# A change to a kernel

A Trainium2 kernel in raw Bass. Each change is traced through the code before it is run; then its result is given, and at the end why.

## The inputs

From the reference program:

~~~python
D_MODEL = 1024
BATCH = 1
SEQ = 256
DEPTH = 2
SC_GROUPS = 8
SC_WIDTH = 512
SC_WIDTH_CONV = 3
CF_GROUPS = 8
CF_WIDTH = 512
CF_WIDTH_CONV = 31
EV_IN = 3 * SC_WIDTH + 2 * CF_WIDTH
EV_OUT_IN = SC_WIDTH + CF_WIDTH
LRU_HEADS = 8
LRU_WIDTH = 512
LRU_BLOCK = LRU_WIDTH // LRU_HEADS
LRU_CONV = 4
LRU_C = 8.0
DIL_PATTERNS = ((128, 1), (512, 4), (2048, 16))
N_DIL_GROUPS = len(DIL_PATTERNS)
DIL_HEADS = 4
DIL_HEAD_DIM = 64
DIL_OUT = DIL_HEADS * DIL_HEAD_DIM
DIL_QKV = N_DIL_GROUPS * DIL_OUT
ATTN_BLOCK = 128
OD_IN = 2 * LRU_WIDTH + 3 * DIL_QKV
OD_OUT_IN = LRU_WIDTH + DIL_OUT
D_FF = 2816
FFN_CONV = 3
N_EVEN = (DEPTH + 1) // 2
N_ODD = DEPTH // 2
EPS = 1e-6
MIX_WIDTH = D_MODEL
POOL_WIDTH = MIX_WIDTH // 2
POOL_WINDOWS = (2, 4, 8, 16)
POOL_GROUPS = len(POOL_WINDOWS)
POOL_GC = POOL_WIDTH // POOL_GROUPS
N_HEADS = 4
QK_NOPE = 128
QK_ROPE = 64
V_HEAD = 128
QK_HEAD = QK_NOPE + QK_ROPE
MLA_WIDTH = N_HEADS * V_HEAD
Q_LORA = 384
KV_LORA = 256
Q_BLOCK = 128
def setup_inputs(seed=0):
    out = dict(first_inputs(seed))
    for name, value in second_inputs(seed + 1).items():
        if name != "x":
            out[name + "_2"] = value
    return out
def setup_inputs(seed=0):
    import zlib
    import numpy as np
    out = dict(_drawn_inputs(seed))
    spreads = {}
    factors = {'ev_cf_conv_b': 4.728,
     'ev_cf_ln_b': 8.0,
     'od_lru_conv_b': 3.863,
     'od_lru_ba': 32.679,
     'od_lru_bx': 8.0,
     'od_q_norm_g': 8.0,
     'od_k_norm_g': 8.0,
     'ffn_conv_b': 8.0,
     'ada_b_2': 6.86,
     'ffn1_norm_2': 8.0,
     'mix_norm_2': 6.043,
     'pool_scale_2': 6.293,
     'q_a_norm_2': 8.0,
     'kv_a_norm_2': 8.0,
     'ffn2_norm_2': 8.0}
    for name, (base, spread) in spreads.items():
        noise = np.random.default_rng([zlib.crc32(name.encode()), seed]).standard_normal(out[name].shape)
        drawn = base * np.exp(spread * noise) if base else spread * noise
        out[name] = __import__('jax').numpy.asarray(drawn.astype(out[name].dtype))
    for name, factor in factors.items():
        out[name] = (out[name] * factor).astype(out[name].dtype)
    return out
~~~

## The kernel

This version passes the check below. Parts that the changes do not touch are left out, as marked.

~~~python
from contextlib import ExitStack
import concourse.bass as bass
from concourse import mybir
F32 = mybir.dt.float32
F32R = mybir.dt.float32r
BF16 = mybir.dt.bfloat16
I32 = mybir.dt.int32
ALU = mybir.AluOpType
ACT = mybir.ActivationFunctionType
AX = mybir.AxisListType
P = 128
D = 1024
S = 256
KD = D // P
# ... lines 15 to 19 left out
NB = S // P
RAW = 3
SPL = 3
UNIT = 2048
ADA_RING = 4
N_ADA = 18
# ... lines 26 to 30 left out
def param_rows():
    r = []
    for l in range(2):
        r.append((f"mixn{l}", "mix_norm_g", (l,), 8))
        r.append((f"ffnn{l}", "ffn_norm_g", (l,), 8))
    r.append(("scw", "ev_sc_conv_w", (0,), 12))
    r.append(("cfb", "ev_cf_conv_b", (0,), 4))
    r.append(("lng", "ev_cf_ln_g", (0,), 4))
    r.append(("lnb", "ev_cf_ln_b", (0,), 4))
    r.append(("lcw", "od_lru_conv_w", (0,), 16))
    r.append(("lcb", "od_lru_conv_b", (0,), 4))
    r.append(("lba", "od_lru_ba", (0,), 4))
    r.append(("lbx", "od_lru_bx", (0,), 4))
    r.append(("lam", "od_lru_lam", (0,), 4))
    r.append(("c", "c_2", (), 8))
    r.append(("qng", "od_q_norm_g", (0,), 1))
    r.append(("kng", "od_k_norm_g", (0,), 1))
    r.append(("cfw", "ev_cf_conv_w", (0,), 124))
    for l in range(2):
        r.append((f"fcw{l}", "ffn_conv_w", (l,), 66))
        r.append((f"fcb{l}", "ffn_conv_b", (l,), 22))
    for l in range(2):
        r.append((f"adab{l}", "ada_b_2", (l,), 72))
    for l in range(2):
        r.append((f"n1{l}", "ffn1_norm_2", (l,), 8))
        r.append((f"n2{l}", "mix_norm_2", (l,), 8))
        r.append((f"n3{l}", "ffn2_norm_2", (l,), 8))
        r.append((f"ps{l}", "pool_scale_2", (l,), 4))
        r.append((f"qa{l}", "q_a_norm_2", (l,), 3))
        r.append((f"kva{l}", "kv_a_norm_2", (l,), 2))
    r.append(("fin", "final_norm_2", (), 8))
    return r
# ... lines 63 to 74 left out
        free[g] -= e[3]
    return cols, len(free), [P - f for f in free]
PCOL, NPG, PG_ROWS = place_params()
# ... lines 78 to 89 stand in the diff
    def put(name, v):
        a, n = CONST[name]
        c[:v.shape[0], a:a + n] = v.reshape(v.shape[0], n)
    put("ident", np.eye(P, dtype=np.float32))
    q = np.arange(P)[:, None]
    k = np.arange(2 * P)[None, :]
# ... lines 96 to 116 left out
    for g in range(4):
        w = 2 ** (g + 1)
        e[:, g] = (w / np.minimum(np.arange(16) + 1, w)).astype(np.float32)
    put("edge", e)
    inv = (np.float32(1.0) / np.power(np.float32(10000.0), np.arange(0, 64, 2, dtype=np.float32) / np.float32(64))).astype(np.float32)
    put("freq", np.tile(inv, 4)[:, None])
    pk = np.zeros((P, 7), np.float32)
# ... lines 124 to 130 stand in the diff
        self.eng, self.sem, self.n = eng, sem, 0
    def mark(self, ins):
        ins.then_inc(self.sem, 1)
        self.n += 1
        return self.n
    def wait(self, n):
        self.eng.wait_ge(self.sem, n)
    def link(self, ins):
        self.wait(self.mark(ins))
# ... lines 140 to 147 left out
U0, NUNITS = stream()
FFNS = ["ffn0", "ffn1", "fa0", "fb0", "fa1", "fb1"]
UNIT_SIZE = {}
for _l in range(2):
    UNIT_SIZE[U0[f"w_in{_l}"] + 2] = KD * 192
    UNIT_SIZE[U0[f"q_b{_l}"]] = UNIT_SIZE[U0[f"q_b{_l}"] + 1] = 3 * 384
for _i in range(4):
    UNIT_SIZE[U0["od_out"] + _i] = 6 * 256
EV_ORDER = [6, 8, 7, 9, 0, 1, 2, 3, 4, 5]
EV_BANK = {3: 6, 4: 0, 5: 1, 6: 4, 7: 5, 8: 2, 9: 3}
OD_ORDER = list(range(13))
W_ORDER = [2, 3, 4, 0, 1]
FILL, _n = {}, 0
for _name, _k in ([("mix0", 4), ("y_ev", 4), ("ffn0", 4), ("mix1", 4), ("y_od", 3), ("ffn1", 4)]
                  + [(f"{_s}{_l}", _k) for _l in range(2) for _s, _k in
                     (("fa", 4), ("w", 4), ("cqn", 1), ("yw", 4), ("fb", 4))]):
    FILL[_name] = _n
    _n += _k
NORMS = ["mix0", "ffn0", "mix1", "ffn1", "fa0", "w0", "fb0", "fa1", "w1", "fb1", "final"]
# ... lines 167 to 176 left out
N_PAR = len(param_rows()) + 2
# ... lines 178 to 187 left out
def build(nc, A, const, out):
    ctx = ExitStack()
    with ctx:
        def sb(name, shape, dt=F32):
            return ctx.enter_context(nc.sbuf_tensor(name, shape, dt))
        def sem(name):
            return ctx.enter_context(nc.semaphore(name))
        raw = sb("raw", [P, RAW, UNIT])
# ... lines 196 to 198 left out
        X = sb("X", [P, KD, S])
        HP = sb("HP", [P, KD, 2, S], F32R)
        HH, HL = HP[:, :, 0, :], HP[:, :, 1, :]
        T = sb("T", [P, KD, S])
        Z = sb("Z", [P, 6720])
        WK = sb("WK", [P, 4608])
        FX = sb("FX", [P, KD * RW], F32R)
        XH = FX[:].rearrange("p (k s) -> p k s", s=RW)
        XL = sb("XL", [P, KD, S], F32R)
        FP = [FX[:, KD * RW - 1024:], FX[:, 0:1024]]
# ... lines 209 to 214 stand in the diff
        PR = sb("PR", [P, (NPG - 1) * P + PG_ROWS[-1]])
        MOD = sb("MOD", [P, N_ADA * KD])
        CN = sb("CN", [P, NCONST])
        GM = sb("GM", [P, 6, KD])
        HG = sb("HG", [P, 4, KD])
        CA = sb("CA", [P, KD])
        SM = sb("SM", [P, 48])
        COS = sb("COS", [P, S])
        SIN = sb("SIN", [P, S])
        RT = sb("RT", [P, 512])
# ... lines 225 to 229 left out
        def bank(i, a=0, n=512, rows=slice(0, P)):
            return PS[rows, i, a:a + n]
        def banks(i, n):
            return PS[:, i:i + n, :].rearrange("p b c -> p (b c)")
        def cn(name, rows=P):
            a, n = CONST[name]
            return CN[0:rows, a:a + n]
        def pc(name, i=0, n=1):
            return PR[:, PCOL[name] + i:PCOL[name] + i + n]
        def cols(t, a, n, w=S):
            return t[:, a:a + n * w].rearrange("p (t s) -> p t s", s=w)
        def pairs(ap, w=S):
            return ap.rearrange("p (t s) -> p t s", s=w)
# ... lines 243 to 248 stand in the diff
        split_done = sem("split_done")
        w_used = sem("w_used")
        ada_in = [sem(f"ada_in{i}") for i in range(ADA_RING)]
        ada_sum = sem("ada_sum")
        ada_used = sem("ada_used")
        ada_out = sem("ada_out")
        ada_rows, ada_taken = sem("ada_rows"), sem("ada_taken")
        aux_in = [sem(f"aux_in{i}") for i in range(3)]
        dv, av = sem("dv"), sem("av")
        x_ready = sem("x_ready")
        sq_ready = sem("sq_ready")
        stat, root = sem("stat"), sem("root")
        t_ready = sem("t_ready")
        hh_ready, h_ready = sem("hh_ready"), sem("h_ready")
        hr_ready, lr_ready = sem("hr_ready"), sem("lr_ready")
        acc = sem("acc")
        g_copy, g_sum = sem("g_copy"), sem("g_sum")
        u_copy, u_sum = sem("u_copy"), sem("u_sum")
        g_first = sem("g_first")
        g_tap = sem("g_tap")
        g_act = sem("g_act")
        f_ready = sem("f_ready")
        fh_ready, fl_ready = sem("fh_ready"), sem("fl_ready")
        z_out = sem("z_out")
        o_done = sem("o_done")
        events = {}
        def ev(name):
            if name not in events:
                events[name] = sem("ev_" + name)
            return events[name]
# ... lines 279 to 324 left out
        def parts_of(n):
            c = UNIT_SIZE.get(n, UNIT)
            src = raw[:, n % RAW, 0:c]
            if n - U0["q_b0"] not in (0, 1) and n - U0["q_b1"] not in (0, 1):
                return [(lambda w: w[:, n % SPL, 0:c], src)]
            src = src.rearrange("p (k h c) -> p k h c", k=3, h=2)
            def place(a, m):
                return lambda w: w[:, n % SPL, 0:c].rearrange("p (k n) -> p k n", k=3)[:, :, a:a + 2 * m].rearrange(
                    "p k (h c) -> p k h c", h=2)
            return [(place(0, HN), src[:, :, :, 0:HN]), (place(2 * HN, HR), src[:, :, :, HN:HN + HR])]
# ... lines 335 to 342 stand in the diff
                slot = raw[:, n % RAW, 0:UNIT_SIZE.get(n, UNIT)]
                sp.dma_start(view(slot), src).then_inc(raw_in[n % RAW], 16)
            def load_in(n0, w, order, width):
                w = w.rearrange("(k p) n -> p k n", p=P)
                k = w.shape[1]
                for i, pair in enumerate(order):
                    c = min(256, width - 256 * pair)
                    load(n0 + i, w[:, :, 256 * pair:256 * pair + c], lambda s: s.rearrange("p (k n) -> p k n", k=k))
            aw = A["ada_w_2"].rearrange("l (k p) n -> p l k n", p=P)
            def load_ada(step):
                g, k = divmod(step, KD)
                if step >= ADA_RING:
                    sp.wait_ge(ada_sum, step - ADA_RING + 1)
                l, v = divmod(g, N_ADA // 2)
                sp.dma_start(ada[:, step % ADA_RING], aw[:, l, k, v * D:(v + 1) * D]).then_inc(ada_in[step % ADA_RING], 16)
            def load_ffn(name, gate, up, down):
# ... lines 359 to 371 left out
                for j in range(NFB):
# ... lines 373 to 377 left out
                        tall(n0 + 4 + 3 * j, j)
                        ada_part(j, 2, 3)
# ... lines 380 to 386 stand in the diff
            load_in(U0["od_out"], A["od_w_out"][0], range(4), D)
            load_ffn("ffn1", A["ffn_w_gate"][1], A["ffn_w_up"][1], A["ffn_w_down"][1])
            for l in range(2):
                load_ffn(f"fa{l}", A["ffn1_w_gate_2"][l], A["ffn1_w_up_2"][l], A["ffn1_w_down_2"][l])
                load_in(U0[f"w_in{l}"], A["w_in_2"][l], W_ORDER, 1216)
                wq = A["w_q_b_2"][l].rearrange("(k p) n -> p k n", p=P)
# ... lines 393 to 399 left out
            for b in range(NB):
                sp.wait_ge(ev("o_sb"), 2 * (b + 1))
                sp.dma_start(out[0].rearrange("(b p) d -> b p d", p=P)[b],
                             Z[:, b * D:(b + 1) * D]).then_inc(o_done, 16)
            sp.wait_ge(o_done, 16 * NB)
        @block.gpsimd
        def _(pool):
# ... lines 407 to 410 left out
            for h in range(8):
                for W, src in ((PW, A["od_lru_wa"]), (PX, A["od_lru_wx"])):
                    s = 64 * (h % 2)
                    pool.dma_start(W[s:s + 64, h // 2, s:s + 64], src[0, h]).then_inc(aux_in[0], 16)
            pool.wait_ge(ev("lru_gates"), 4)
            pool.dma_start(PW[:], A["pool_w_2"][0].rearrange("g c d -> c g d")).then_inc(aux_in[1], 16)
            pool.wait_ge(ev("pool_full"), 1)
            pool.dma_start(PW[:], A["pool_w_2"][1].rearrange("g c d -> c g d")).then_inc(aux_in[2], 16)
        @block.tensor
        def _(pe):
            mm = pe.matmul
            H, F = (HH, HL), (FH, FL)
            def raw_unit(n, dst, shift, first=None, between=None, narrow=P):
                w = weights(n, KD)
                rows = (P, narrow)
                width = RW if shift else S
                v = 4 * NORMS.index(first) if first else 0
                for m in range(2):
                    if m and first in ADA_GAP and first[0] == "f":
                        pe.wait_ge(ada_taken, list(ADA_GAP).index(first) + 1)
# ... lines 431 to 474 left out
            def spin(n, bk=5):
                for _ in range(n):
                    mm(pairs(bank(bk), P), lhsT=ZB[:], rhs=over(ZB[:], 4), start=True, stop=True)
# ... lines 478 to 497 left out
            def norm(name):
                v = NORMS.index(name)
                for t in range(KD):
                    if t % 2 == 0:
                        pe.wait_ge(sq_ready, 4 * v + t // 2 + 1)
                    last = mm(bank(7, 0, S), lhsT=cn("ones"), rhs=cols(WK, 0, KD)[:, t, :],
                              start=t == 0, stop=t == KD - 1)
                last.then_inc(stat, 1)
# ... lines 506 to 563 left out
            def attend(st, l, rounds):
# ... lines 565 to 588 left out
                def values(r):
# ... lines 590 to 593 left out
                    for dst, chain in rd["values"]:
                        for i, (v, c) in enumerate(chain):
                            last = mm(dst, lhsT=v, rhs=WK[:, rd["PT"] + c * P:rd["PT"] + (c + 1) * P],
                                      start=i == 0, stop=i == len(chain) - 1)
# ... lines 598 to 618 stand in the diff
                if u >= 4:
                    pe.wait_ge(z_out, (u - 2) // 2)
                project(U0["ev_in"] + u, EV_BANK[u], fill="mix0" if u == 3 else None)
            pe.wait_ge(ev("g_tanh"), 2)
            spin(112, 6)
            pe.wait_ge(ev("cf_conv"), 4)
            for t in range(4):
                last = mm(bank(7, 0, S), lhsT=cn("ones"), rhs=cols(Z, 1144, 4)[:, t, :], start=t == 0, stop=t == 3)
            last.then_inc(ev("ln_sum"), 1)
            spin(12, 6)
            pe.wait_ge(ev("ln_sq"), 1)
            for t in range(4):
                last = mm(bank(7, 0, S), lhsT=cn("ones"), rhs=cols(WK, 0, 4)[:, t, :], start=t == 0, stop=t == 3)
            last.then_inc(ev("ln_var"), 1)
            spin(20, 6)
            for u in range(4):
                project(U0["ev_out"] + u, u, fill="y_ev" if u == 0 else None)
            ffn(0, "ffn0")
            def qk_stat(i):
                pe.wait_ge(z_out, 9 + 4 + i + 1)
                if i:
                    pe.wait_ge(ev("qk_root"), i)
                mm(bank(7), lhsT=cn("headones"), rhs=WK[:, (i % 2) * 512:(i % 2 + 1) * 512],
                   start=True, stop=True).then_inc(ev("qk_stat"), 1)
            first_units(U0["od_in"], "mix1")
            for u in range(3, 13):
                pe.wait_ge(z_out, 9 + {3: 1, 4: 1, 5: 3, 6: 3}.get(u, u - 3))
# ... lines 646 to 648 left out
                if u in (3, 4):
                    pe.wait_ge(aux_in[0], 16 * 16)
                    for t in (2 * u - 6, 2 * u - 5):
                        pe.wait_ge(ev("lru_xc"), t + 1)
                        if t >= 2:
                            pe.wait_ge(ev("lru_tanh"), t - 1)
# ... lines 655 to 659 left out
                if 5 <= u <= 10:
                    if u in (6, 10):
                        pe.wait_ge(ev("lru_tanh"), 4)
# ... lines 663 to 668 left out
            pe.wait_ge(z_out, 22)
# ... lines 670 to 686 left out
            for l in range(2):
# ... lines 688 to 692 left out
                for u in range(3, 5):
# ... lines 694 to 696 left out
                    if u == 3:
                        pe.wait_ge(ev("mq_sq"), 3 * l + 3)
                        for a, c, k in ((0, 0, 3), (3, S, 2)):
                            for t in range(k):
                                last = mm(bank(7, c, S), lhsT=cn("ones"), rhs=cols(WK, 0, 5)[:, a + t, :],
# ... lines 702 to 708 stand in the diff
                        pe.wait_ge(h_ready, FILL[f"cqn{l}"] + 1)
                    hq = lambda p, k: H[p][:, k, :]
                    if i == 1:
                        pe.wait_ge(ada_taken, list(ADA_GAP).index(f"w{l}") + 1)
# ... lines 713 to 761 left out
            for b in range(NB):
                for h in range(2):
                    for t in range(4):
                        if b == 0:
                            pe.wait_ge(t_ready, 4 * NORMS.index("final") + (4 * h + t) // 2 + 1)
                        last = pe.transpose(bank(2 * b + h, t * P, P), T[:, 4 * h + t, b * P:(b + 1) * P], cn("ident"))
                    last.then_inc(ev("out_turned"), 1)
# ... lines 769 to 789 stand in the diff
                act.wait_ge(raw_in[n % RAW], 16 * (n // RAW + 1) + 16 * (6 // RAW) * off)
                if n >= SPL:
                    act.wait_ge(w_used, n - SPL + 1 + 6 * off)
                for dst, src in parts_of(n):
                    last = A_(dst(wh), src, ACT.Copy)
                last.then_inc(hi_done, 1)
            def raw(name, c, gain, shift=None, after=None):
                act.wait_ge(x_ready, 4 * NORMS.index(name) + c + 1)
                if after is not None and c == 2:
                    act.wait_ge(w_used, after)
                if gain is not None:
                    if shift is not None and c in (0, 2):
                        A_(XH[:, 2 * c:2 * c + 4, S:RW], SH[:, shift, 2 * c:2 * c + 4, :], ACT.Copy)
                    for t in (2 * c, 2 * c + 1):
                        last = A_(XH[:, t, 0:S], X[:, t, :], ACT.Copy, scale=gain(t))
                    last.then_inc(hr_ready, 1)
                for i in {0: (0,), 1: (1,), 2: (), 3: (2, 3)}[c]:
                    A_(cols(WK, 0, KD)[:, 2 * i:2 * i + 2, :], X[:, 2 * i:2 * i + 2, :], ACT.Square).then_inc(sq_ready, 1)
            def ada_take(name, bk):
                act.wait_ge(ada_rows, list(ADA_GAP).index(name) + 1)
                A_(AR[0:4, :].rearrange("p (h c) -> p h c", h=2), PS[0:4, bk:bk + 2, :], ACT.Copy).then_inc(ada_taken, 1)
            def norm(name, shift=None, deferred=None):
                v = NORMS.index(name)
                if deferred is not None:
                    hi(deferred)
                act.wait_ge(stat, v + 1)
                A_(RT[:, 0:S], bank(7, 0, S), ACT.Sqrt, scale=1.0 / D, bias=cn("eps")).then_inc(root, 1)
                def half(i):
                    for c in (i, i + 1):
                        act.wait_ge(t_ready, 4 * v + c + 1)
                        if shift is None:
                            A_(HH[:, 2 * c:2 * c + 2, :], T[:, 2 * c:2 * c + 2, :], ACT.Copy).then_inc(hh_ready, 1)
                        else:
                            for t in (2 * c, 2 * c + 1):
                                last = A_(HH[:, t, :], T[:, t, :], ACT.Identity, bias=MOD[:, shift + t:shift + t + 1])
                            last.then_inc(hh_ready, 1)
                return lambda: half(0), lambda: half(2)
            def fill(chunks, ready):
                for c in range(chunks):
                    ready(c)
                    A_(HH[:, 2 * c:2 * c + 2, :], T[:, 2 * c:2 * c + 2, :], ACT.Copy).then_inc(hh_ready, 1)
# ... lines 831 to 837 left out
            def ffn(f, chain):
                n0, fb, conv = U0[FFNS[f]], f * NFB, f < 2
                def part(j, par, ng, nu, nd, off=0, mid=None):
# ... lines 841 to 849 left out
                    if conv:
                        act.wait_ge(g_sum, j + (fb + 1))
                        for m in range(2):
                            c = PCOL[f"fcw{f}"] + 2 * 22 + m
                            b = PCOL[f"fcb{f}"] + m
                            last = A_(C[:, m * S:(m + 1) * S], E[:, m * S:(m + 1) * S], ACT.Identity,
                                      scale=PR[:, bass.ds(2 * j + c, 1)], bias=PR[:, bass.ds(2 * j + b, 1)])
# ... lines 857 to 862 left out
                    if start and not conv:
                        for m in range(2):
                            last = A_(C[:, m * S:(m + 1) * S], C[:, m * S:(m + 1) * S], ACT.Silu,
                                      bias=BI[:, 4 * j + m:4 * j + m + 1])
                        last.then_inc(g_act, 1)
                    else:
                        A_(C, C, ACT.Silu).then_inc(g_act, 1)
# ... lines 870 to 872 left out
                    if not start:
                        A_(pairs(G), PS[:, 6:8, S:], ACT.Copy).then_inc(u_copy, 1)
# ... lines 875 to 878 left out
                    if isinstance(j, int) and j == 0:
                        A_(TF[0], pairs(G), ACT.Copy).then_inc(fh_ready, 1)
                    else:
                        A_(FP[par][:, 0:512], G, ACT.Copy).then_inc(fh_ready, 1)
# ... lines 883 to 893 left out
            def softmax(st, l, rounds):
# ... lines 895 to 904 left out
                def turned(r):
# ... lines 906 to 908 left out
                        act.wait_ge(ev(st + "_o"), l * R + r)
                    n = rd["w"] * len(rd["heads"])
# ... lines 911 to 926 stand in the diff
            for u in range(8):
                act.wait_ge(w_used, n0 + u + 1)
                if u == 1:
                    second()
                if u < 3:
                    hi(n0 + u + 3)
                if u == 1:
                    act.wait_ge(z_out, 2)
                    A_(WK[:, 0:512], WK[:, 0:512], ACT.Tanh, scale=0.5).then_inc(ev("g_tanh"), 1)
# ... lines 936 to 938 left out
                elif u == 3:
                    act.wait_ge(z_out, 3)
                    A_(WK[:, 512:1024], b, ACT.Tanh, scale=0.5).then_inc(ev("g_tanh"), 1)
                elif u < 6:
                    A_(Z[:, EV["B"] + 512 * (u - 4):][:, 0:512], b, ACT.Copy).then_inc(z_out, 1)
                else:
                    A_(Z[:, EV["C"] + 512 * (u - 6):][:, 0:512], b, ACT.Copy).then_inc(z_out, 1)
                if u >= 3:
# ... lines 947 to 956 stand in the diff
                   bias=pc("lnb", t)).then_inc(ev("y_cf"), 1)
            def ready(c):
# ... lines 959 to 963 left out
            def lam_exp():
                act.wait_ge(ev("lam_abs"), 1)
                A_(SM[:, 32:36], SM[:, 32:36], ACT.Exp, scale=-1.0).then_inc(ev("lam_exp"), 1)
# ... lines 967 to 970 left out
            first, second = norm("mix1", deferred=U0["od_in"] + 2)
            n0 = U0["od_in"]
            def lru_tanh(t):
                act.wait_ge(ev("lru_gates"), t + 1)
                b = 4 + t % 2
                A_(T[:, 4 + t, :], bank(b, 0, S), ACT.Tanh, scale=0.5, bias=SM[:, t:t + 1])
                A_(WK[:, 1024 + t * S:1024 + (t + 1) * S], bank(b, S, S), ACT.Tanh, scale=0.5,
                   bias=SM[:, 4 + t:5 + t]).then_inc(ev("lru_tanh"), 1)
            def lru_decay(t):
                act.wait_ge(ev("lru_tanh"), t + 1)
                A_(T[:, 4 + t, :], T[:, 4 + t, :], ACT.Tanh, scale=SM[:, 8 + t:9 + t],
                   bias=SM[:, 8 + t:9 + t]).then_inc(ev("lru_decay"), 1)
            for u in range(13):
# ... lines 984 to 989 left out
                elif u == 2:
                    act.wait_ge(z_out, 12)
                    A_(Z[:, OD["G"]:OD["G"] + 512], Z[:, OD["G"]:OD["G"] + 512], ACT.Gelu_apprx_tanh)
                elif u < 4:
                    A_(Z[:, OD["G"] + 512 * (u - 2):][:, 0:512], b, ACT.Gelu_apprx_tanh).then_inc(z_out, 1)
                elif u < 10:
# ... lines 996 to 998 left out
                    A_(Z[:, OD["Q"] + 512 * i:][:, 0:512], b, ACT.Copy).then_inc(ev("qk_out"), 1)
                    if i >= 2:
                        act.wait_ge(ev("qk_stat"), i - 1)
                    A_(WK[:, (i % 2) * 512:(i % 2 + 1) * 512], b, ACT.Square).then_inc(z_out, 1)
                else:
# ... lines 1004 to 1013 stand in the diff
                    act.wait_ge(ev("lru_decay"), 4)
                    A_(WK[:, 2048:3072], T[:, 4:8, :].rearrange("p t s -> p (t s)"), ACT.Sqrt).then_inc(ev("lru_sqrt"), 1)
                if 5 <= u <= 10:
# ... lines 1017 to 1020 left out
                    A_(RT[:], bank(7), ACT.Sqrt, bias=cn("eps")).then_inc(ev("qk_root"), 1)
            rounds = dilated_rounds()
            exps, turned = softmax("dil", 0, rounds)
            def taken(r):
# ... lines 1025 to 1028 left out
                A_(T[:, 4 + t:4 + t + n, rd["b"] * P:(rd["b"] + 1) * P],
                   PS[:, 7, t * P:(t + n) * P].rearrange("p (t s) -> p t s", s=P), ACT.Copy).then_inc(ev("dil_taken"), 1)
# ... lines 1031 to 1047 left out
            for l in range(2):
# ... lines 1049 to 1057 left out
                first, second = norm(f"w{l}", shift=m0 + 24, deferred=U0[f"w_in{l}"] + 2)
                n0 = U0[f"w_in{l}"]
                for u in range(5):
# ... lines 1061 to 1071 left out
                    elif u == 2:
                        act.wait_ge(ev("mq_raw"), 3 * l + 3)
                        z = Z[:, ML["C"] + 1024:][:, 0:S]
                        A_(z, z, ACT.Identity, bias=BI[:, 4:5]).then_inc(ev("mq_out"), 1)
                        act.wait_ge(ev("mq_out"), 3 * l + 3)
                        A_(WK[:, 1024:1280], z, ACT.Square).then_inc(ev("mq_sq"), 1)
                        z = Z[0:64, ML["KX"]:ML["KX"] + S]
                        A_(z, z, ACT.Identity, bias=BI[0:64, 5:6])
# ... lines 1080 to 1091 stand in the diff
                A_(Z[:, ML["QN"]:ML["QN"] + 512], bank(0), ACT.Copy).then_inc(ev("q_out"), 1)
                hi(nq + 3)
                act.wait_ge(w_used, nq + 2)
                A_(Z[:, ML["QN"] + 512:ML["QN"] + 1024], bank(2), ACT.Copy).then_inc(ev("q_out"), 1)
                A_(Z[:, ML["QR"]:ML["QR"] + 512], bank(1), ACT.Copy).then_inc(ev("q_out"), 1)
                hi(nq + 4)
                act.wait_ge(w_used, nq + 3)
                for b in range(NB):
                    A_(Z[:, ML["V"] + 512 * b:][:, 0:512], bank(5 + 2 * b), ACT.Copy).then_inc(ev("v_out"), 1)
# ... lines 1101 to 1103 left out
                def taken(r):
                    rd = rounds[r]
                    act.wait_ge(ev("mla_o"), 2 * l + r + 1)
                    A_(T[:, 4:8, r * P:(r + 1) * P], pairs(bank(rd["o"]), P), ACT.Copy).then_inc(ev("mla_taken"), 1)
# ... lines 1108 to 1124 left out
            for b in range(NB):
                act.wait_ge(ev("out_turned"), 2 * b + 1)
                A_(Z[:, b * D:b * D + 512], bank(2 * b), ACT.Copy).then_inc(ev("o_sb"), 1)
                act.wait_ge(ev("out_turned"), 2 * b + 2)
                A_(Z[:, b * D + 512:(b + 1) * D], bank(2 * b + 1), ACT.Copy).then_inc(ev("o_sb"), 1)
        @block.vector
        def _(dve):
            own = Steps(dve, dv)
            tt, ts, stt = dve.tensor_tensor, dve.tensor_scalar, dve.scalar_tensor_tensor
            def lo(n, off=0):
                if n >= NUNITS:
                    return
                dve.wait_ge(hi_done, n + 1 + 6 * off)
                for dst, src in parts_of(n):
                    last = tt(dst(wl), src, dst(wh).bitcast(F32), ALU.subtract)
                last.then_inc(split_done, 1)
            def ada_read(name, bk=6):
                at, n = ADA[name], ADA_GAP[name]
                dve.wait_ge(ada_used, list(ADA_GAP).index(name) + 1)
                m = MOD[:, KD * at:KD * (at + n)].rearrange("p (v t) -> p v t", t=KD)
                tt(m, bank(bk, 0, 4 * KD).rearrange("p (t v) -> p v t", v=4)[:, 0:n, :], m, ALU.add).then_inc(ada_out, n)
# ... lines 1146 to 1152 left out
            def norm(name, gain, shift=None, deferred=None, before=None):
                v = NORMS.index(name)
                if name != "final":
                    raw_lo(name, 3, gain)
                if before is not None:
                    lo(before)
                if deferred is not None:
                    lo(deferred)
                dve.wait_ge(root, v + 1)
                own.link(dve.reciprocal(RS[:, 0:S], RT[:, 0:S]))
                def chunk(c):
                    dve.wait_ge(x_ready, 4 * v + c + 1)
                    for t in (2 * c, 2 * c + 1):
                        last = stt(T[:, t, :], X[:, t, :], gain(t), RS[:, 0:S], ALU.mult, ALU.mult)
                    last.then_inc(t_ready, 1)
                def rest(c):
                    dve.wait_ge(hh_ready, FILL[name] + c + 1)
                    dve.wait_ge(t_ready, 4 * v + c + 1)
                    if shift is None:
                        tt(HL[:, 2 * c:2 * c + 2, :], T[:, 2 * c:2 * c + 2, :], HH[:, 2 * c:2 * c + 2, :].bitcast(F32),
                           ALU.subtract).then_inc(h_ready, 1)
                    else:
                        for t in (2 * c, 2 * c + 1):
                            last = stt(HL[:, t, :], T[:, t, :], MOD[:, shift + t:shift + t + 1],
                                       HH[:, t, :].bitcast(F32), ALU.add, ALU.subtract)
                        last.then_inc(h_ready, 1)
                if name == "final":
                    for c in range(4):
                        chunk(c)
                    return
                def half(c):
                    chunk(c)
                    chunk(c + 1)
                    rest(c)
                    rest(c + 1)
                return lambda: half(0), lambda: half(2)
# ... lines 1189 to 1310 left out
            def attention(st, l, rounds):
                R = len(rounds)
                def masked(r):
# ... lines 1314 to 1321 left out
                    if st == "dil":
                        m = mask[:, :, P:2 * P] if rd["b"] == 0 else mask
                        kk = m.shape[2]
                        if rd["b"] == 0:
                            shape = lambda a: a.rearrange("p (h g k) -> p h g k", h=n, k=kk)
                            m = m.unsqueeze(1).to_broadcast([P, n, 3, kk])
                        else:
                            shape = lambda a: a.rearrange("p (h k) -> p h k", h=n)
# ... lines 1330 to 1338 left out
                    ts(SM[:, c + 4:c + 4 + n], SM[:, c:c + n], -rd["scale"], None, ALU.mult).then_inc(ev(st + "_max"), 1)
# ... lines 1340 to 1348 left out
                        s = WK[:, rd["S"] + i * w:rd["S"] + (i + 1) * w]
                        last = ts(s, s, SM[:, c + 12 + i:c + 13 + i], None, ALU.mult)
                    last.then_inc(ev(st + "_probs"), 1)
# ... lines 1352 to 1360 stand in the diff
            own.link(dve.tensor_copy(ang, RS[:, S:2 * S].bitcast(I32)))
            own.link(ts(ang, ang, cn("freq"), None, ALU.mult))
# ... lines 1363 to 1365 left out
            src = ang
            for part in two_pi_parts():
                own.link(stt(r, k, -part, src, ALU.mult, ALU.add))
                src = r
            r2 = WK[:, 3840:4096]
            own.link(ts(r2, r, TWO_PI / 4, None, ALU.add))
            own.link(ts(k, r2, TWO_PI / 2, -TWO_PI, ALU.is_gt, ALU.mult))
            own.link(tt(r2, r2, k, ALU.add))
# ... lines 1374 to 1391 stand in the diff
                own.link(stt(GM[:, 3 * l + i, :], MOD[:, m + 8:m + 16], 1.0, pc(f"n{i + 1}{l}", 0, KD), ALU.add, ALU.mult))
            def half_cols(l, i):
                m = 72 * l + 48 * i
                own.link(ts(HG[:, 2 * l + i, :], MOD[:, m + 16:m + 24], 0.5, None, ALU.mult))
            def shift_cols(l, i):
                m = MOD[:, 72 * l + 24 * i:72 * l + 24 * i + 8]
# ... lines 1398 to 1404 left out
            for u, dst in enumerate((Z[:, EV["A"]:EV["A"] + 512], WK[:, 0:512], Z[:, EV["A"] + 512:EV["A"] + 1024])):
                dve.wait_ge(w_used, n0 + u + 1)
                b = (0, 4, 2)[u]
                tt(pairs(dst), PS[:, b:b + 2, 0:S], over(RS[:, 0:S], 2), ALU.mult).then_inc(z_out, 1)
                if u == 0:
                    first()
                    lo(n0 + 3)
# ... lines 1412 to 1417 stand in the diff
                dve.wait_ge(z_out, 1 + 2 * i)
                g = WK[:, 512 * i:512 * (i + 1)]
                own.link(ts(g, g, 0.5, 0.5, ALU.mult, ALU.add))
                own.mark(tt(U[:, 2 * i:2 * i + 2, 30:], pairs(g), pairs(Z[:, EV["A"] + 512 * i:][:, 0:512]), ALU.mult))
# ... lines 1422 to 1440 left out
            for i in range(2):
                tt(SP_[:, 2 * i:2 * i + 2, 2:], pairs(bank(2 + i)), pairs(Z[:, EV["C"] + 512 * i:][:, 0:512]),
                   ALU.mult).then_inc(z_out, 1)
            dve.wait_ge(z_out, 9)
# ... lines 1445 to 1471 left out
            def lru_cols():
# ... lines 1473 to 1495 left out
            first, second = norm("mix1", mixn1, deferred=U0["od_in"] + 2, before=U0["od_in"] + 1)
# ... lines 1497 to 1589 left out
            for l in range(2):
# ... lines 1591 to 1602 left out
                first, second = norm(f"w{l}", gain(1), shift=m0 + 24, deferred=U0[f"w_in{l}"] + 2, before=U0[f"w_in{l}"] + 1)
                n0 = U0[f"w_in{l}"]
                for u in range(3):
                    dve.wait_ge(w_used, n0 + u + 1)
                    b = (5, 0, 2)[u]
                    if u < 2:
                        tt(pairs(Z[:, ML["C"] + 512 * u:][:, 0:512]), PS[:, b:b + 2, 0:S], over(RS[:, 0:S], 2), ALU.mult)
                        dve.tensor_reduce(BI[:, 2 * u:2 * u + 2], PS[:, b:b + 2, S:RW], AX.X, ALU.add).then_inc(ev("mq_raw"), 1)
                    else:
# ... lines 1612 to 1614 left out
                        dve.tensor_reduce(BI[0:64, 5:6], PS[0:64, 3, S:RW], AX.X, ALU.add).then_inc(ev("mq_raw"), 1)
# ... lines 1616 to 1622 left out
                for u in range(1, 4):
                    lo(n0 + u + 3)
                dve.wait_ge(ev("mq_root"), l + 1)
                own.link(dve.reciprocal(RS[:], RT[:]))
                ZC = cols(Z, ML["C"], 5)
# ... lines 1628 to 1637 stand in the diff
                for g in range(4):
                    d = 2 ** g
                    a = 2 ** (g + 1) - 1
                    own.link(tt(dst[:, g:, a:], src[:, g:, a:], src[:, g:, a - d:16 + S - d], ALU.add))
                    src, dst, other = dst, other, dst
# ... lines 1643 to 1663 left out
                dve.wait_ge(ev("tables"), 2)
# ... lines 1665 to 1717 left out
~~~

## The check

Each version is built for the chip and then run in the instruction-level simulator with its race detector on. The run must end, and the outputs must be finite and agree with the reference within bounds. A version can fail by a data race, a semaphore race, a deadlock, NaN or inf, wrong values, a read of memory that it has not written, or a refusal by the build. The simulator fills memory that was never written with NaN and refuses most reads of bytes that still belong to an earlier tile.

## Change 1, to the kernel above

~~~diff
--- before.py
+++ after.py
@@ -78,12 +78,13 @@
 CONST = {}
 def const_layout():
     at = 0
-    for name, n in (("ident", P), ("mask", 3 * 2 * P), ("ones", P), ("headones", P), ("rot", P), ("cmask", 2 * P),
-                    ("krdup", P), ("krrot", P), ("pick", 7), ("edge", 4 * 16), ("freq", 1), ("eps", 1), ("one", 1)):
+    for name, n in (("ident", P), ("ones", P), ("freq", 1), ("eps", 1), ("mask", 3 * 2 * P), ("headones", P), ("rot", P),
+                    ("cmask", 2 * P), ("krdup", P), ("krrot", P), ("pick", 7), ("edge", 4 * 16)):
         CONST[name] = (at, n)
         at += n
     return at
 NCONST = const_layout()
+NFIRST = 2 * P + 2
 def constants():
     import numpy as np
     c = np.zeros((P, NCONST), np.float32)
@@ -124,7 +125,6 @@
     pk[:, 3] = 1.0
     put("pick", pk)
     put("eps", np.full((P, 1), EPS, np.float32))
-    put("one", np.ones((P, 1), np.float32))
     return c
 class Steps:
     def __init__(self, eng, sem):
@@ -209,6 +209,7 @@
         FH = [f[:, 0:512].rearrange("p (k s) -> p k s", s=S) for f in FP]
         FL = [f[:, 512:1024].rearrange("p (k s) -> p k s", s=S) for f in FP]
         TF = sb("FH0", [P, 2, S], F32R)[:], sb("FL0", [P, 2, S], F32R)[:]
+        G0 = sb("G0", [P, KD])
         SH = sb("SH", [P, 6, KD, 2], F32R)
         BI = sb("BI", [P, 8])
         AR = sb("AR", [P, D])
@@ -243,6 +244,7 @@
         def over(ap, n):
             return ap.unsqueeze(1).to_broadcast([ap.shape[0], n, ap.shape[1]])
         mask = cn("mask").rearrange("p (g k) -> p g k", g=3)
+        mixn_in, const2_in = sem("mixn_in"), sem("const2_in")
         x_in, const_in, par_in, pos_in = sem("x_in"), sem("const_in"), sem("par_in"), sem("pos_in")
         raw_in = [sem(f"raw_in{i}") for i in range(RAW)]
         hi_done = sem("hi_done")
@@ -335,8 +337,9 @@
         block = ctx.enter_context(nc.Block())
         @block.sync
         def _(sp):
-            sp.dma_start(Z[:, 0:2048].rearrange("p (b d) -> p b d", b=NB),
-                         A["x"][0].rearrange("(b p) d -> p b d", p=P)).then_inc(x_in, 16)
+            for h in range(2):
+                sp.dma_start(Z[:, 0:2048].rearrange("p (b d) -> p b d", b=NB)[:, :, 512 * h:512 * h + 512],
+                             A["x"][0].rearrange("(b p) d -> p b d", p=P)[:, :, 512 * h:512 * h + 512]).then_inc(x_in, 16)
             def load(n, src, view, off=0):
                 if n >= RAW:
                     sp.wait_ge(split_done, n - RAW + 1 + 6 * off)
@@ -380,7 +383,23 @@
                     else:
                         ada_part(j, 0, 1, 2, 3)
                         tall(n0 + 32, j)
-            load_in(U0["ev_in"], A["ev_w_in"][0], EV_ORDER, 2560)
+            w = A["ev_w_in"][0]
+            load_in(U0["ev_in"], w, EV_ORDER[:3], 2560)
+            sp.dma_start(CN[:, NFIRST:], const[:, NFIRST:]).then_inc(const2_in, 16)
+            for name, src, index, rows in param_rows():
+                g, r = divmod(PCOL[name], P)
+                v = A[src]
+                for i in index:
+                    v = v[i]
+                dst = AR[r:r + rows, g * P:(g + 1) * P]
+                if name in ("qng", "kng"):
+                    for h in range(2):
+                        sp.dma_start(dst[:, 64 * h:64 * h + 64], v.unsqueeze(0)).then_inc(par_in, 16)
+                    continue
+                if len(v.shape) == 2:
+                    v = v.rearrange("k c -> (k c)")
+                sp.dma_start(dst, v.rearrange("(t p) -> t p", p=P)).then_inc(par_in, 16)
+            load_in(U0["ev_in"] + 3, w, EV_ORDER[3:], 2560)
             load_in(U0["ev_out"], A["ev_w_out"][0], range(4), D)
             load_ffn("ffn0", A["ffn_w_gate"][0], A["ffn_w_up"][0], A["ffn_w_down"][0])
             load_in(U0["od_in"], A["od_w_in"][0], OD_ORDER, 3328)
@@ -598,21 +617,28 @@
                     last.then_inc(ev(st + "_o"), 1)
                 return scores, turn, values
             pe.wait_ge(const_in, 16)
-            pe.wait_ge(x_in, 16)
+            pe.wait_ge(mixn_in, 16)
+            pe.transpose(bank(4, 0, KD), AR[0:KD, 640:768], cn("ident")[0:KD, 0:KD]).then_inc(ev("mixn_turned"), 1)
             for i in range(4):
+                pe.wait_ge(x_in, 16 * (i // 2 + 1))
                 for m in range(2):
                     for b in range(NB):
                         last = pe.transpose(bank(i, m * S + b * P, P), Z[:, b * D + (2 * i + m) * P:][:, 0:P], cn("ident"))
                 last.then_inc(ev("x_turned"), 1)
-            pe.wait_ge(par_in, 16 * N_PAR)
-            for g in range(NPG):
-                r = PG_ROWS[g]
-                last = pe.transpose(bank(4 + g // 4, (g % 4) * P, r), WK[0:r, g * P:(g + 1) * P], cn("ident")[0:r, 0:r])
-            last.then_inc(ev("par_turned"), 1)
             pe.wait_ge(ev("zeros"), 1)
+            def turn_params():
+                pe.wait_ge(const2_in, 16)
+                pe.wait_ge(par_in, 16 * N_PAR)
+                for g in range(NPG):
+                    r = PG_ROWS[g]
+                    last = pe.transpose(bank(2 + g // 4, (g % 4) * P, r), AR[0:r, g * P:(g + 1) * P], cn("ident")[0:r, 0:r])
+                last.then_inc(ev("par_turned"), 1)
             def first_units(n0, name):
                 raw_unit(n0, 0, False, first=name, between=lambda: norm(name))
                 raw_unit(n0 + 1, 4, False)
+                if name == "mix0":
+                    turn_params()
+                    pe.wait_ge(ev("par_out"), NPG)
                 raw_unit(n0 + 2, 2, False)
             first_units(U0["ev_in"], "mix0")
             for u in range(3, 10):
@@ -702,7 +728,6 @@
                                           start=t == 0, stop=t == k - 1)
                         last.then_inc(ev("mq_stat"), 1)
                 ada_sum_rows(f"w{l}", 2)
-                spin(26, 1)
                 for i in range(2):
                     w = weights(U0[f"q_b{l}"] + i, 3)
                     if i == 0:
@@ -769,21 +794,9 @@
         @block.scalar
         def _(act):
             A_ = act.activation
-            act.dma_start(CN[:], const).then_inc(const_in, 16)
+            act.dma_start(CN[:, 0:NFIRST], const[:, 0:NFIRST]).then_inc(const_in, 16)
+            act.dma_start(AR[0:KD, 640:768], A["mix_norm_g"][0].rearrange("(t p) -> t p", p=P)).then_inc(mixn_in, 16)
             act.dma_start(RS[:, S:2 * S].bitcast(I32), A["positions_2"].to_broadcast([P, S])).then_inc(pos_in, 16)
-            for name, src, index, rows in param_rows():
-                g, r = divmod(PCOL[name], P)
-                v = A[src]
-                for i in index:
-                    v = v[i]
-                dst = WK[r:r + rows, g * P:(g + 1) * P]
-                if name in ("qng", "kng"):
-                    for h in range(2):
-                        act.dma_start(dst[:, 64 * h:64 * h + 64], v.unsqueeze(0)).then_inc(par_in, 16)
-                    continue
-                if len(v.shape) == 2:
-                    v = v.rearrange("k c -> (k c)")
-                act.dma_start(dst, v.rearrange("(t p) -> t p", p=P)).then_inc(par_in, 16)
             def hi(n, off=0):
                 if n >= NUNITS:
                     return
@@ -911,16 +924,13 @@
                     A_(WK[:, rd["PT"]:rd["PT"] + n], banks(rd["pt"], rd["ns"])[:, 0:n],
                        ACT.Copy).then_inc(ev(st + "_turned"), 1)
                 return exps, turned
-            for n in range(3):
-                hi(n)
-            act.wait_ge(ev("angles"), 2)
-            A_(SIN[:], WK[:, 3584:3840], ACT.Sin).then_inc(ev("tables"), 1)
-            A_(COS[:], WK[:, 3840:4096], ACT.Sin).then_inc(ev("tables"), 1)
-            act.wait_ge(ev("par_out"), NPG)
-            A_(CA[:], pc("c", 0, 8), ACT.Silu).then_inc(ev("silu_c"), 1)
+            act.wait_ge(ev("mixn_out"), 1)
             act.wait_ge(const_in, 16)
+            hi(0)
             for c in range(4):
-                raw("mix0", c, lambda t: pc("mixn0", t))
+                raw("mix0", c, lambda t: G0[:, t:t + 1])
+            hi(1)
+            hi(2)
             first, second = norm("mix0")
             first()
             n0 = U0["ev_in"]
@@ -947,10 +957,15 @@
                     hi(n0 + u + 3)
             hi(n0 + 11)
             hi(n0 + 12)
+            act.wait_ge(ev("angles"), 2)
+            A_(SIN[:], WK[:, 3584:3840], ACT.Sin).then_inc(ev("tables"), 1)
+            A_(COS[:], WK[:, 3840:4096], ACT.Sin).then_inc(ev("tables"), 1)
             act.wait_ge(ev("ln_diff"), 1)
             A_(WK[:, 0:1024], Z[:, EV["A"]:EV["A"] + 1024], ACT.Square).then_inc(ev("ln_sq"), 1)
             act.wait_ge(ev("ln_var"), 1)
             A_(RT[:, 0:S], bank(7, 0, S), ACT.Sqrt, scale=1.0 / CF, bias=cn("eps")).then_inc(ev("ln_root"), 1)
+            act.wait_ge(ev("par_out"), NPG)
+            A_(CA[:], pc("c", 0, 8), ACT.Silu).then_inc(ev("silu_c"), 1)
             act.wait_ge(ev("ln_normed"), 1)
             for t in range(4):
                 A_(T[:, 4 + t, :], cols(Z, EV["A"], 4)[:, t, :], ACT.Silu, scale=pc("lng", t),
@@ -1004,10 +1019,11 @@
                     A_(cols(Z, OD["V"], 2, QKV)[:, :, 256 * (u - 10):256 * (u - 9)], pairs(b),
                        ACT.Copy).then_inc(z_out, 1)
                 hi(n0 + u + 3)
+                if u in (3, 4):
+                    act.wait_ge(ev("lru_cols"), 1)
+                    for t in (2 * u - 6, 2 * u - 5):
+                        lru_tanh(t)
                 if u == 4:
-                    act.wait_ge(ev("lru_cols"), 1)
-                    for t in range(4):
-                        lru_tanh(t)
                     for t in range(4):
                         lru_decay(t)
                 if u == 5:
@@ -1080,12 +1096,15 @@
                     else:
                         A_(cols(Z, ML["U"], 4, 16 + S)[:, 2 * (u - 3):2 * (u - 2), 16:], pairs(b),
                            ACT.Copy).then_inc(ev("pool_in"), 1)
+                    if u == 4:
+                        act.wait_ge(ev("mq_normed"), 5 * l + 5)
+                        A_(HH[:, 0:5, :], pairs(Z[:, 0:1280]), ACT.Copy).then_inc(hh_ready, 1)
                     hi(n0 + u + 3)
-                act.wait_ge(ev("mq_stat"), l + 1)
-                A_(RT[:, 0:S], bank(7, 0, S), ACT.Sqrt, scale=1.0 / 384, bias=cn("eps"))
-                A_(RT[:, S:2 * S], bank(7, S, S), ACT.Sqrt, scale=1.0 / 256, bias=cn("eps")).then_inc(ev("mq_root"), 1)
-                act.wait_ge(ev("mq_normed"), 5 * l + 5)
-                A_(HH[:, 0:5, :], pairs(Z[:, 0:1280]), ACT.Copy).then_inc(hh_ready, 1)
+                    if u == 3:
+                        act.wait_ge(ev("mq_stat"), l + 1)
+                        A_(RT[:, 0:S], bank(7, 0, S), ACT.Sqrt, scale=1.0 / 384, bias=cn("eps"))
+                        A_(RT[:, S:2 * S], bank(7, S, S), ACT.Sqrt, scale=1.0 / 256,
+                           bias=cn("eps")).then_inc(ev("mq_root"), 1)
                 nq = U0[f"q_b{l}"]
                 ada_take(f"w{l}", 2)
                 act.wait_ge(w_used, nq + 1)
@@ -1352,9 +1371,6 @@
                 return masked, probs
             dve.memset(SM[:, 15:16], 0.0).then_inc(f_ready, 1)
             dve.memset(SM[:, 14:15], 0.0).then_inc(fl_ready, 1)
-            for i in range(4):
-                dve.wait_ge(ev("x_turned"), i + 1)
-                dve.tensor_copy(X[:, 2 * i:2 * i + 2, :], pairs(bank(i))).then_inc(x_ready, 1)
             dve.wait_ge(pos_in, 16)
             dve.wait_ge(const_in, 16)
             ang, k, r = WK[:, 3072:3328], WK[:, 3328:3584], WK[:, 3584:3840]
@@ -1374,18 +1390,18 @@
             top = 3.1415925
             ts(r, r, top, -top, ALU.min, ALU.max).then_inc(ev("angles"), 1)
             ts(r2, r2, top, -top, ALU.min, ALU.max).then_inc(ev("angles"), 1)
-            dve.wait_ge(ev("par_turned"), 1)
-            for g in range(NPG):
-                dve.tensor_copy(PR[:, g * P:g * P + PG_ROWS[g]],
-                                bank(4 + g // 4, (g % 4) * P, PG_ROWS[g])).then_inc(ev("par_out"), 1)
-            dve.wait_ge(ev("par_out"), NPG)
-            for l in range(2):
-                own.mark(dve.tensor_copy(MOD[:, 72 * l:72 * l + 72], pc(f"adab{l}", 0, 72)))
-            for n in range(3):
-                lo(n)
-            mixn0 = lambda t: pc("mixn0", t)
+            dve.wait_ge(ev("mixn_turned"), 1)
+            dve.tensor_copy(G0[:], bank(4, 0, KD)).then_inc(ev("mixn_out"), 1)
+            for i in range(4):
+                dve.wait_ge(ev("x_turned"), i + 1)
+                dve.tensor_copy(X[:, 2 * i:2 * i + 2, :], pairs(bank(i))).then_inc(x_ready, 1)
+            dve.wait_ge(ev("mixn_out"), 1)
+            lo(0)
+            mixn0 = lambda t: G0[:, t:t + 1]
             for c in range(3):
                 raw_lo("mix0", c, mixn0)
+            lo(1)
+            lo(2)
             first, second = norm("mix0", mixn0)
             def gain_cols(l, i):
                 m = 72 * l + 24 * i
@@ -1412,6 +1428,13 @@
                 if u == 1:
                     second()
                     lo(n0 + 4)
+                    dve.wait_ge(ev("par_turned"), 1)
+                    for g in range(NPG):
+                        dve.tensor_copy(PR[:, g * P:g * P + PG_ROWS[g]],
+                                        bank(2 + g // 4, (g % 4) * P, PG_ROWS[g])).then_inc(ev("par_out"), 1)
+                    dve.wait_ge(ev("par_out"), NPG)
+                    for l in range(2):
+                        own.mark(dve.tensor_copy(MOD[:, 72 * l:72 * l + 72], pc(f"adab{l}", 0, 72)))
             for i in range(2):
                 lo(n0 + 5 + i)
                 dve.wait_ge(ev("g_tanh"), 1 + i)
@@ -1628,10 +1651,10 @@
                 for t in range(5):
                     c, g = (0, pc(f"qa{l}", t)) if t < 3 else (S, pc(f"kva{l}", t - 3))
                     stt(ZC[:, t, :], ZC[:, t, :], g, RS[:, c:c + S], ALU.mult, ALU.mult).then_inc(ev("mq_normed"), 1)
-                lo(n0 + 7)
                 dve.wait_ge(hh_ready, FILL[f"cqn{l}"] + 1)
                 dve.wait_ge(ev("mq_normed"), 5 * l + 5)
                 tt(HL[:, 0:5, :], pairs(Z[:, 0:1280]), HH[:, 0:5, :].bitcast(F32), ALU.subtract).then_inc(h_ready, 1)
+                lo(n0 + 7)
                 dve.wait_ge(ev("pool_in"), 2 * l + 2)
                 WA, WB = cols(WK, 0, 4, 16 + S), cols(WK, 1088, 4, 16 + S)
                 src, dst, other = UP, WA, WB
~~~

### Trace

**Step 1. Hunks in order.**
1. `CONST` reordered: ident, ones, freq, eps come first; "one" dropped; `NFIRST = 2*P+2`.
2. `put("one", ...)` removed.
3. New SBUF buffer `G0` [P, 8].
4. New semaphores `mixn_in`, `const2_in`.
5. SP: the load of x splits in two DMAs, both incrementing `x_in`.
6. SP: three `ev_in` units, then the CN tail, then the parameter rows into `AR`, then the remaining units.
7. PE: mixn transpose into bank 4; `x_in` waited on per i; parameter transposes move to banks 2 and 3 between units 1 and 2.
8. PE: `spin(26, 1)` removed.
9. ACT: CN head and mixn DMAs; parameter DMAs removed.
10. ACT start: tables and silu removed; `raw` takes its gain from `G0`.
11. ACT: tables and silu reappear around the layer norm.
12. ACT: `lru_tanh` split over u = 3 and 4.
13. ACT: the `mq_root` and HH work moves into the u loop.
14. DVE: copies of x placed after the angles; G0 copy; parameter copies move to u == 1; `lo(n0 + 7)` moves later.

**Step 2. Constant layout.** ident is 0..127, ones 128..255, freq 256, eps 257, so 258 = `NFIRST`, and the two DMAs tile CN exactly. The first part holds everything used early: `cn("ident")` and `cn("ones")` on PE after `const_in`, `cn("freq")` on DVE after `const_in`, `cn("eps")` on ACT after its `act.wait_ge(const_in, 16)`. Does anyone read the tail before it lands? PE waits `const2_in` in `turn_params`, DVE waits `par_turned`, and ACT waits `par_out`, all before the mask, headones or edge readers that are printed. This closes. A use of `cn("one")` in an omitted line cannot be excluded, but no printed line has one.

**Step 3. Parameter rows in AR.** The rows total 616, which fits five groups of 128, or 640 columns, if packing gives NPG = 5 (the placement is partly omitted). The mixn block at 640:768 then lies outside them, and AR has 1024 columns. `par_in` receives one increment per row entry plus one extra for qng and one for kng, which is `N_PAR`. The wait is for the full total, `16 * N_PAR`, so shared increments do no harm there. The later AR writer is `ada_take`, behind `ada_rows` from PE, and PE issues the printed AR reads earlier in its program. No fault is visible.

**Step 4. x load.** The new lines are

`for h in range(2): sp.dma_start(Z...[:, :, 512*h:512*h+512], ...).then_inc(x_in, 16)`

and, on PE, `pe.wait_ge(x_in, 16 * (i // 2 + 1))`. For i = 0 and 1 the threshold is 16 and the reads are Z columns b*1024 + 0..511, the h = 0 half. For i = 2 and 3 the threshold is 32 and the reads are the h = 1 half.

Nothing stands between the two `dma_start` calls on SP, so both are in flight at once. Can `x_in >= 16` be met with the h = 0 half incomplete? The Trainium skill, in its DMA page, says a DMA's 16 is made of separate increments from engines that finish independently, and that with two DMAs in flight on one semaphore the first one's threshold can be passed by the second's early completions. The rows here are 128 partitions, so k = 16 and each DMA posts sixteen +1 writes. For example, 15 from h = 0 and 1 from h = 1 make 16 while eight partitions of the first half may still be missing. The same page says completion is not FIFO per issuing engine, so both being on the SP queue does not close it.

The earlier version had one DMA and a wait of 16, the complete total. Does any other wait cover h = 0 before the reads at i = 0? PE has waited `const_in` and `mixn_in`, which concern ACT's DMAs, and nothing orders those after x. The suspicion stays open: the wait at 16 can be satisfied by different increments, and the transposes at i = 0 and 1 are not ordered after the DMA writing their bytes.

**Step 5. Other shared DMA semaphores, for contrast.** `raw_in[n % RAW]` is one semaphore per slot, and a reload waits `split_done` first. `o_done` and `par_in` are waited on at totals, and `aux_in[0]` at 16*16, also a total. `const2_in` and `mixn_in` have one DMA each. Only `x_in` has an intermediate threshold with two DMAs in flight.

**Step 6. PSUM banks at the start.** mixn goes to bank 4, and DVE copies it to `G0` before its first copy of x. Unit 1 later writes bank 4, behind `hr_ready`, which follows ACT's reading of `G0` after `mixn_out`. `turn_params` writes banks 2 and 3 after units 0 and 1, whose operands need all four `x_ready`, so the copies of banks 2 and 3 are over. Unit 2 writes banks 2 and 3 after `par_out` reaches NPG. These are ordered.

**Step 7. Deadlock at the start.** ACT does `hi(0)`, then raw c = 0..3. DVE gives `x_ready` 1..4, then `lo(0)`, `raw_lo` 0..2, `lo(1)`, `lo(2)`. PE needs `split_done` 1 and 2 for units 0 and 1, and then waits `par_in`, which SP issued before load 3 and which needs nothing. At u = 1 DVE runs `second()` and `lo(4)`. `lo(4)` needs ACT's `hi(4)`, which needs load 4 (`split_done` 2) and `w_used` 2, both already available after unit 1. Then DVE waits `par_turned`, which PE posts after unit 1. Unit 2 then proceeds. There is no cycle.

**Step 8. Later moves.** ACT at u = 3 issues `hi(n0 + 6)` before waiting `mq_stat`; DVE's `lo` calls up to n0 + 6 therefore finish before its `mq_root` wait. At u = 4 ACT waits `mq_normed`, which DVE supplies after `mq_root`. `lo(n0 + 7)` now follows the HL subtraction, matching `hi(n0 + 7)` following the HH copy. For `lru_tanh`, PE posts gates t = 0, 1 at u = 3 and t = 2, 3 at u = 4, and ACT consumes them in that order; PE's wait `lru_tanh >= t - 1` is met by u = 3's calls. No cycle shows in the printed lines. The tables now read WK 3584..4095 after the even input units; printed writers there use WK 0..2047, while omitted DVE lines are unknown.

**Step 9. Weighing.** The count of `x_in` is the sole fault found: a threshold of 16 fed by two unordered DMAs of 16 each. It exists statically on the first PE wait for x, so a race detector should meet it at the very start. It is chiefly a semaphore race; the unordered read of Z is its consequence. The residual doubt is whether the detector treats two DMAs from one issuing queue as ordered. The forecast is a semaphore race on `x_in`.

Verdict before the run: it fails with a semaphore race (chance of passing: 20 in 100).

### Result

The version failed with a semaphore race.

~~~text
SemaphoreRace: PE (I-917) waits for semaphore $102 x_in >= 16, which can be met by SP (I-52) (incremented it to 16) and also by SP (I-53) (incremented it to 32): on hardware the wait may pass after either.
~~~

## Trying a fix

Step 4 found this fault: SP I-52 and I-53 are the two halves of x, and PE I-917 is the wait for `x_in >= 16` at i = 0. Each half needs a semaphore of its own, which keeps the split load; `x_in` has no second printed misuse.

~~~diff
--- before.py
+++ after.py
@@ -245,5 +245,5 @@
             return ap.unsqueeze(1).to_broadcast([ap.shape[0], n, ap.shape[1]])
         mask = cn("mask").rearrange("p (g k) -> p g k", g=3)
-        mixn_in, const2_in = sem("mixn_in"), sem("const2_in")
+        mixn_in, const2_in, x2_in = sem("mixn_in"), sem("const2_in"), sem("x2_in")
         x_in, const_in, par_in, pos_in = sem("x_in"), sem("const_in"), sem("par_in"), sem("pos_in")
         raw_in = [sem(f"raw_in{i}") for i in range(RAW)]
@@ -340,5 +340,5 @@
             for h in range(2):
                 sp.dma_start(Z[:, 0:2048].rearrange("p (b d) -> p b d", b=NB)[:, :, 512 * h:512 * h + 512],
-                             A["x"][0].rearrange("(b p) d -> p b d", p=P)[:, :, 512 * h:512 * h + 512]).then_inc(x_in, 16)
+                             A["x"][0].rearrange("(b p) d -> p b d", p=P)[:, :, 512 * h:512 * h + 512]).then_inc((x_in, x2_in)[h], 16)
             def load(n, src, view, off=0):
                 if n >= RAW:
@@ -621,5 +621,5 @@
             pe.transpose(bank(4, 0, KD), AR[0:KD, 640:768], cn("ident")[0:KD, 0:KD]).then_inc(ev("mixn_turned"), 1)
             for i in range(4):
-                pe.wait_ge(x_in, 16 * (i // 2 + 1))
+                pe.wait_ge((x_in, x2_in)[i // 2], 16)
                 for m in range(2):
                     for b in range(NB):
~~~

Each semaphore now has one DMA and is waited on at its full 16, so no other increment can meet either wait, and i = 0, 1 and i = 2, 3 each follow the DMA that fills their Z columns. One more semaphore is the only new resource. The stop came at the start, so a later fault in the moved tables, parameter turns or `lru_tanh` calls may still show. Chance of passing: 70 in 100.

The patched version passed the check.

The pass confirms the cause and the patch cures it: each semaphore counts one DMA, though the patched version was not run on a chip. The split load and its early start at i = 0 stay, and no printed line calls for another mend. "Each half needs a semaphore of its own" is too strong, since waiting for 32 before i = 0 would also do, at the price of that early start. "PE I-917 is the wait" of i = 0 is likely only; i = 1 waits for 16 too.

## Why change 1 failed

The deciding rule is in the Trainium skill's DMA page: a DMA's 16 arrives as separate increments of engines that finish independently, so two DMAs in flight on one semaphore can pass the first threshold early. PE on a chip could then transpose parts of `Z` where the first half of x has not landed. Before the change, one DMA supplied the whole 16 that PE waited for.

The trace in hindsight. Step 4 decided it, with the right semaphore, threshold and pair of DMAs; step 5 rightly set it apart from semaphores waited on at totals. The recount gives 258 first constant columns, 616 parameter rows and eight partitions per engine at k = 16.

The failing run settles the doubt in step 9 for these two DMAs on one queue: the checker does not treat their increments of `x_in` as ordered. Steps 3, 6 and 8 rest partly on left-out lines (packing, `raw_unit`, DVE lines). The failing run does not test steps 6 to 8; the patched version keeps the lines they discuss and passes, so it agrees with them as a whole, without testing any of those hunks alone.

To carry over. When several DMAs that can be in flight together count on the same semaphore, as after a split, check every wait below their combined total: a count of 16 no longer shows that the first one has landed, even if one queue issued them.
